# A change to a kernel

A Trainium2 kernel in Tile. Each change is traced through the code before it is run; then its result is given, and at the end why.

## The inputs

From the reference program:

~~~python
D_MODEL = 1024
BATCH = 1
SEQ = 256
DEPTH = 2
GRID_W = 64
CTX_LEN = 256
ROPE_THETA = 10000.0
NORM_EPS = 1e-6
LB_FLOOR = 1e-30
Q_BLOCK = 128
CHUNK = 64
DA_HEADS = 4
DA_QK_DIM = 64
DA_V_DIM = 2 * DA_QK_DIM
HG_HEADS = 4
HG_K_DIM = 64
HG_V_DIM = 64
GD_HEADS = 4
GD_K_DIM = 64
GD_V_DIM = 64
GD_CONV = 3
FFN_CONV = 3
D_FF = 2816
DA_QK_W = DA_HEADS * 2 * DA_QK_DIM
DA_V_W = DA_HEADS * DA_V_DIM
HG_K_W = HG_HEADS * HG_K_DIM
HG_V_W = HG_HEADS * HG_V_DIM
GD_K_W = GD_HEADS * GD_K_DIM
GD_V_W = GD_HEADS * GD_V_DIM
MIX_W = DA_V_W + HG_V_W + GD_V_W
IN_SPLIT = (DA_QK_W, DA_QK_W, DA_V_W, HG_K_W, HG_V_W, 2 * HG_K_W, HG_V_W,
            2 * GD_K_W + GD_V_W, 2 * GD_HEADS, 2 * GD_HEADS, GD_V_W)
IN_COLS = sum(IN_SPLIT)
F32 = jnp.float32
kernel_name = "hybrid_diffattn_hgrn2_gdn_convffn_dit"
_drawn_inputs = setup_inputs
def setup_inputs(seed: int = 0) -> dict:
    key = jax.random.key(seed)
    ks = jax.random.split(key, 24)
    def nrm(k, shape, s):
        return jax.random.normal(k, shape, F32) * s
    dt = jnp.exp(jax.random.uniform(ks[15], (DEPTH, 2, GD_HEADS), F32, math.log(1e-3), math.log(1e-1)))
    return {
        'x': nrm(ks[0], (BATCH, SEQ, D_MODEL), 1.0),
        'c': nrm(ks[1], (BATCH, D_MODEL), 1.0),
        'ctx': nrm(ks[2], (BATCH, CTX_LEN, D_MODEL), 1.0),
        'c_ctx': nrm(ks[3], (D_MODEL,), 1.0),
        'ada_w': nrm(ks[4], (DEPTH, D_MODEL, 6 * D_MODEL), 0.5 * D_MODEL ** -0.5),
        'ada_b': nrm(ks[5], (DEPTH, 6 * D_MODEL), 0.01),
        'norm_g': 1.0 + nrm(ks[6], (DEPTH, 4, D_MODEL), 0.02),
        'w_in': nrm(ks[7], (DEPTH, D_MODEL, IN_COLS), D_MODEL ** -0.5),
        'w_out': nrm(ks[8], (DEPTH, MIX_W, D_MODEL), MIX_W ** -0.5),
        'da_lambda': nrm(ks[9], (DEPTH, 4, DA_QK_DIM), 0.1),
        'da_subln_g': 1.0 + nrm(ks[10], (DEPTH, DA_V_DIM), 0.02),
        'hg_lb_logits': nrm(ks[11], (DEPTH, 2, HG_K_W), 0.1),
        'hg_norm_g': 1.0 + nrm(ks[12], (DEPTH, HG_V_DIM), 0.02),
        'gd_conv_w': nrm(ks[13], (DEPTH, GD_CONV, 2 * GD_K_W + GD_V_W), GD_CONV ** -0.5),
        'gd_a_log': jnp.log(jax.random.uniform(ks[14], (DEPTH, 2, GD_HEADS), F32, 1.0, 16.0)),
        'gd_dt_bias': dt + jnp.log(-jnp.expm1(-dt)),
        'gd_norm_g': 1.0 + nrm(ks[16], (DEPTH, GD_V_DIM), 0.02),
        'ffn_w_up': nrm(ks[17], (DEPTH, D_MODEL, 2 * D_FF), D_MODEL ** -0.5),
        'ffn_conv_w': nrm(ks[18], (DEPTH, FFN_CONV, 2 * D_FF), FFN_CONV ** -0.5),
        'ffn_conv_b': nrm(ks[19], (DEPTH, 2 * D_FF), 0.01),
        'ffn_w_down': nrm(ks[20], (DEPTH, D_FF, D_MODEL), D_FF ** -0.5),
    }
def setup_inputs(seed=0):
    import zlib
    import numpy as np
    out = dict(_drawn_inputs(seed))
    spreads = {}
    factors = {'norm_g': 2.873,
     'da_lambda': 4.228,
     'da_subln_g': 8.0,
     'hg_lb_logits': 8.0,
     'hg_norm_g': 8.0,
     'gd_norm_g': 8.0,
     'ffn_conv_b': 8.0}
    for name, (base, spread) in spreads.items():
        noise = np.random.default_rng([zlib.crc32(name.encode()), seed]).standard_normal(out[name].shape)
        drawn = base * np.exp(spread * noise) if base else spread * noise
        out[name] = jnp.asarray(drawn.astype(out[name].dtype))
    for name, factor in factors.items():
        out[name] = (out[name] * factor).astype(out[name].dtype)
    return out
~~~

## The kernel

This version passes the check below. Parts that the changes do not touch are left out, as marked.

~~~python
import itertools
import math
from contextlib import ExitStack
import numpy as np
import concourse.bacc as bacc
import concourse.bass as bass
import concourse.tile as tile
from concourse import mybir
from concourse.bass_utils import run_bass_kernel_spmd
F32 = mybir.dt.float32
F32R = mybir.dt.float32r
U32 = mybir.dt.uint32
AF = mybir.ActivationFunctionType
ALU = mybir.AluOpType
AX = mybir.AxisListType
PSUM = bass.MemoryType.PSUM
P = 128
D = 1024
KT = 8
DEPTH = 2
NCTX = 256
NTOK = 512
DFF = 2816
GROUPS = [(0, 8), (8, 8), (16, 6)]
EPS = 1e-6
LEVELS = 6
SPLIT = 4
POOL_LO = 2
R2, RAW, WHI, WLO = 16, 3, 3, 3
UPS, HEAD = 6, 6
RATE = 110, 110, 60, 70, 28, 24
GD_Q, GD_K, GD_V, GD_G = 0, 2, 4, 6
HG_Q, HG_G, HG_F, HG_I = 8, 10, 12, 16
DA_K, DA_V, DA_Q = 18, 22, 26
N_IN = 30
def in_columns():
    base = np.cumsum([0, 512, 512, 512, 256, 256, 512, 256, 768, 8, 8, 256])
    daq, dak, dav, hgq, hgi, hgf, hgg, gdq, ga, gb, gdg = base[:11].tolist()
    starts = [gdq + 128 * i for i in range(6)] + [gdg, gdg + 128]
    starts += [hgq, hgq + 128, hgg, hgg + 128]
    starts += [hgf + 128 * i for i in range(4)] + [hgi, hgi + 128]
    starts += [dak + 128 * i for i in range(4)]
    starts += [dav + 128 * i for i in range(4)]
    starts += [daq + 128 * i for i in range(4)]
    ab = []
    for h2 in range(2):
        for kind in (ga, gb):
            for d in range(2):
                for hp in range(2):
                    ab.append(kind + d * 4 + hp * 2 + h2)
    return starts, ab
V_OFF = {}
_n = 0
for _name, _w in (("g", 32), ("adab", 48), ("subln", 1), ("lbl", 4), ("hgn", 1), ("gdn", 1),
                  ("cw", 18), ("fw", 132), ("fb", 44), ("alog", 4), ("dt", 4)):
    V_OFF[_name] = (_n, _w)
    _n += _w
V_N = _n
C_OFF = {}
_n = 0
for _name, _w in (("ident", 128), ("ones", 128), ("bones", 128), ("lf", 128), ("lb", 128),
                  ("perm", 128), ("i64", 64), ("inc2", 128), ("ninc2", 128), ("pstr2", 128),
                  ("hgm", 6 * 64), ("cos", 256), ("sin", 256), ("eps", 1), ("one", 1)):
    C_OFF[_name] = (_n, _w)
    _n += _w
C_N = _n
def constants():
    c = np.zeros((P, C_N), np.float32)
    def put(name, a):
        o, w = C_OFF[name]
        c[:, o:o + w] = a
    i = np.arange(P)
    put("ident", np.eye(P))
    put("ones", 1.0)
    same = (i[:, None] // 64) == (i[None] // 64)
    put("bones", same)
    put("lf", same & (i[:, None] <= i[None]))
    put("lb", same & (i[:, None] >= i[None]))
    pm = np.zeros((P, P))
    for m in range(2):
        for d in range(32):
            pm[m * 64 + d + 32, m * 64 + d] = -1.0
            pm[m * 64 + d, m * 64 + d + 32] = 1.0
    put("perm", pm)
    r, j = i[:, None] % 64, np.arange(64)[None]
    put("i64", r == j)
    big = np.float32(1e30)
    inc = np.concatenate([j >= r, j <= r], 1)
    strict = np.concatenate([j < r, j > r], 1)
    inc, strict = (np.concatenate([t[:, 64:], t[:, :64]], 1) for t in (inc, strict))
    put("inc2", inc)
    put("ninc2", -big * ~inc)
    put("pstr2", big * ~strict)
    hg = []
    for lev in range(LEVELS):
        b = 1 << lev
        sib = (r // (2 * b)) == (j // (2 * b))
        rl, jl = (r // b) % 2 == 0, (j // b) % 2 == 0
        hg.append(sib & (rl != jl))
    put("hgm", np.concatenate(hg, 1))
    n_freq = 16
    freq = np.float32(10000.0) ** (-np.arange(n_freq, dtype=np.float32) / np.float32(n_freq))
    tok = np.arange(256)
    ang = np.concatenate([(tok // 64).astype(np.float32)[:, None] * freq, (tok % 64).astype(np.float32)[:, None] * freq], -1)
    put("cos", np.cos(ang.T)[i % 32])
    put("sin", np.sin(ang.T)[i % 32])
    put("eps", EPS)
    put("one", 1.0)
    return c
TABLES = {"le": "natural_log_exp_and_others", "silu": "silu_and_others", "sig": "sigmoid_and_others"}
def order_of(d):
    return list(range(8)) if d == 0 else [3, 2, 1, 0, 7, 6, 5, 4]
class Kernel:
    def __init__(self, ctx, tc, I, out, dbg=None):
        self.tc, self.nc, self.I, self.out, self.dbg = tc, tc.nc, I, out, dbg
        self.table, self.table_ins, self.members, self.prev_members = None, None, [], []
        E = ctx.enter_context
        self.cp = E(tc.tile_pool(name="cp", bufs=1))
        self.pool = E(tc.tile_pool(name="pool", bufs=1))
        self.ps = {n: E(tc.tile_pool(name=f"ps{n}", bufs=b, space=PSUM)) for n, b in (("d", 2), ("a", 2), ("g", 2), ("h", 2))}
        self.BUFS = {"h": 8, "g": 5, "fk": 4, "qk": 5, "kq": 2, "r2": R2, "d2": 3, "g2": 3, "h2": 4, "hv": 1, "raw": RAW, "whi": WHI, "wlo": WLO}
        self.uid = 0
        self.ring = itertools.cycle(["g"] * 5 + ["kq"] * 2 + ["fk"] * 4)
        self.memo, self.mod = {}, {}
    def nm(self, s):
        self.uid += 1
        return f"{s}_{self.uid}"
    def pg(self, tag, name, dtype=F32):
        return self.pool.tile([P, 1024], dtype, tag=tag, bufs=self.BUFS[tag], name=self.nm(name))
    def tmp(self, tag, name):
        return self.pool.tile([P, 512], F32, tag=tag, bufs=self.BUFS[tag], name=self.nm(name))
    def alt(self, n):
        return self.nc.gpsimd if n % POOL_LO == 1 else self.nc.vector
    def halves(self, tag, name):
        t = self.pg(tag, name)
        return [t[:, :512], t[:, 512:]]
    def small(self, tag, w, bufs=2):
        return self.pool.tile([P, w], F32, tag=f"s{tag}", bufs=bufs, name=self.nm("s" + tag))
    def bank(self, p, name):
        return self.ps[p].tile([P, 512], F32, tag="b", name=self.nm(name))
    def dump(self, name, ap):
        if self.dbg is not None and name in self.dbg:
            self.nc.sync.dma_start(self.dbg[name], ap)
    def _dep(self, ins, names):
        x = getattr(ins, "ins", ins)
        for n in names:
            self.tc.add_manual_dep(
                x, n, mybir.DependencyInfo(mybir.DependencyClass.NoSync, mybir.DependencyReason.DATA), reason="table order")
        return x.name
    def tables(self, want):
        if self.table == want:
            return
        ins = self.nc.scalar.preload_act_table_set(TABLES[want])
        names = list(self.members)
        if self.table_ins is not None:
            names.append(self.table_ins)
        self.table_ins = self._dep(ins, names)
        self.members = []
        self.table = want
    def act(self, out, in_, func, scale=1.0, bias=None, accum_out=None):
        want = {AF.Exp: "le", AF.Ln: "le", AF.Silu: "silu", AF.Sigmoid: "sig"}.get(func)
        kw = {}
        if bias is not None:
            kw["bias"] = bias
        if accum_out is not None:
            kw["accum_out"] = accum_out
        if want is not None:
            self.tables(want)
        ins = self.nc.scalar.activation(out, in_, func, scale=scale, **kw)
        if want is not None:
            self.members.append(self._dep(ins, [self.table_ins]))
        return ins
    def load_consts(self):
        nc = self.nc
        self.c = self.cp.tile([P, C_N], F32, name="consts")
        self.v = [self.cp.tile([P, V_N], F32, name=f"vec{l}") for l in range(DEPTH)]
        self.cT = self.cp.tile([P, KT, 2], F32, name="cT")
        self.cs = self.cp.tile([P, KT, 32], F32, name="cs")
        nc.sync.dma_start(self.cT, self.I["cT"])
        nc.sync.dma_start(self.c, self.I["consts"])
        nc.sync.dma_start(self.v[0], self.I["vec"][0])
        self.load_x(0)
        nc.vector.memset(self.cs, 0.0)
        self.act(self.cs[:, :, 0:2], self.cT, AF.Silu)
    def load_x(self, ly):
        self.x = []
        for k in range(KT):
            t = self.tmp("r2", "x")
            if ly == 0:
                self.nc.sync.dma_start(t, self.I["xT"][:, k, :])
            else:
                self.nc.sync.dma_start(t[:, NCTX:], self.xs[:, k, :])
            self.x.append(t)
    def C(self, name, a=0, b=None):
        o, w = C_OFF[name]
        return self.c[:, o + a:o + (w if b is None else b)]
    def V(self, ly, name, a=0, b=None):
        o, w = V_OFF[name]
        return self.v[ly][:, o + a:o + (w if b is None else b)]
    def load_raw(self, src, cols):
        raw = self.pg("raw", "raw")
        self.nc.sync.dma_start(raw[:, :cols], src)
        return raw
    def wload(self, src, kg=8, m=128, eng=None):
        nc = self.nc
        cols = kg * m
        raw = self.load_raw(src, cols)
        hi = self.pg("whi", "whi", F32R)
        lo = self.pg("wlo", "wlo", F32R)
        nc.scalar.copy(hi[:, :cols], raw[:, :cols])
        (eng or nc.vector).tensor_sub(lo[:, :cols], raw[:, :cols], hi[:, :cols].bitcast(F32))
        view = lambda t: t[:, :cols].rearrange("p (k m) -> p k m", m=m)
        return view(hi), view(lo)
    def dense(self, ps, w, acts, lo, hi, start=True, stop=True):
        nc = self.nc
        wh, wl = w
        n = len(acts)
        for k in range(n):
            ah, al = acts[k][:, 0, lo:hi], acts[k][:, 1, lo:hi]
            nc.tensor.matmul(ps, wh[:, k, :], ah, start=start and k == 0, stop=False)
            nc.tensor.matmul(ps, wl[:, k, :], ah, start=False, stop=False)
            nc.tensor.matmul(ps, wh[:, k, :], al, start=False, stop=stop and k == n - 1)
    def dense_gen(self, ps, w, acts, lo, hi):
        nc = self.nc
        wh, wl = w
        n = len(acts)
        for k in range(n):
            ah, al = acts[k][:, 0, lo:hi], acts[k][:, 1, lo:hi]
            nc.tensor.matmul(ps, wh[:, k, :], ah, start=k == 0, stop=False)
            nc.tensor.matmul(ps, wl[:, k, :], ah, start=False, stop=False)
            nc.tensor.matmul(ps, wh[:, k, :], al, start=False, stop=k == n - 1)
            if k % 3 == 2:
                yield
    def split_act(self, page, src, lo, hi, eng="v"):
        self.nc.scalar.copy(page[:, 0, lo:hi], src)
        e = self.nc.vector if eng == "v" else self.nc.gpsimd
        e.tensor_sub(page[:, 1, lo:hi], src, page[:, 0, lo:hi].bitcast(F32))
    def act_page(self, tag, name):
        return self.pg(tag, name, F32R).rearrange("p (s t) -> p s t", s=2)
    def ada(self, ly, blocks):
        nc = self.nc
        if ly not in self.mod:
            self.mod[ly] = self.cp.tile([P, 48, 2], F32, name=f"mod{ly}")
        mod = self.mod[ly]
        for j in blocks:
            ps = self.bank("d", "ada")
            for kc in range(4):
                w = self.load_raw(self.I["ada_w"][ly, j, kc], 1024).rearrange("p (k n) -> p k n", k=2)
                for kk in range(2):
                    k = 2 * kc + kk
                    g = k % 4
                    nc.tensor.matmul(ps[32 * g:32 * g + 32, :], self.cs[:, k, :], w[:, kk, :], start=k < 4, stop=k >= 4,
                                     tile_position=(0, 32 * g))
            st = self.tmp("d2", "adas")
            nc.vector.tensor_copy(st, ps)
            ps2 = self.bank("d", "ada2")
            for i in range(4):
                nc.tensor.transpose(ps2[:, 128 * i:128 * i + 128], st[:, i * 128:(i + 1) * 128], self.C("ident"))
            sm = self.small("adr", 8)
            nc.vector.reduce_sum(sm, ps2.rearrange("p (a g s) -> p a s g", a=4, g=4)[:, :, 0:2, :], axis=AX.X)
            nc.vector.tensor_tensor(
                mod[:, 4 * j:4 * j + 4, :], sm.rearrange("p (a s) -> p a s", s=2),
                self.V(ly, "adab", 4 * j, 4 * j + 4).unsqueeze(2).to_broadcast([P, 4, 2]), ALU.add)
    def ada_col(self, ly, piece, k, s):
        return self.mod[ly][:, piece * 8 + k, s:s + 1]
    def ada_scale(self, ly, which, half):
        key = "sc", ly, which, half
        if key not in self.memo:
            t = self.cp.tile([P, 4, 2], F32, name=f"sc{ly}_{which}_{half}")
            c = 8 * (1 if which == 0 else 4) + 4 * half
            g = self.V(ly, "g", 16 * which + 4 * half, 16 * which + 4 * half + 4).unsqueeze(2).to_broadcast([P, 4, 2])
            self.nc.vector.scalar_tensor_tensor(t, self.mod[ly][:, c:c + 4, :], 1.0, g, ALU.add, ALU.mult)
            self.memo[key] = t
        return self.memo[key]
    def ada_gate(self, ly, which):
        if ("gt", ly, which) not in self.memo:
            t = self.cp.tile([P, 8, 2], F32, name=f"gt{ly}_{which}")
            piece = 2 if which == 0 else 5
            g = self.V(ly, "g", 16 * which + 8, 16 * which + 16).unsqueeze(2).to_broadcast([P, 8, 2])
            self.nc.vector.tensor_tensor(t, self.mod[ly][:, piece * 8:piece * 8 + 8, :], g, ALU.mult)
            self.memo["gt", ly, which] = t
        return self.memo["gt", ly, which]
    def streams(self, lo):
        return [(s, 256 * s, 256 * s + 256) for s in range(2) if 256 * s >= lo]
    def sumsq_begin(self):
        return self.bank("a", "ss")
    def sumsq_add(self, ps, k, src, a, b):
        sq = self.tmp("g2", "sq")
        self.nc.scalar.activation(sq[:, a:b], src, AF.Square)
        g = k % 4
        self.nc.tensor.matmul(ps[32 * g:32 * g + 32, a:b], self.C("ones", 0, 32), sq[:, a:b], start=k < 4, stop=k >= 4,
                              tile_position=(0, 32 * g))
    def sumsq_end(self, ps, a, b):
        nc = self.nc
        s1 = self.tmp("h2", "ss1")
        nc.vector.tensor_copy(s1[:, a:b], ps[:, a:b])
        ps2 = self.bank("a", "ss2")
        nc.tensor.matmul(ps2[:, a:b], self.C("ones"), s1[:, a:b], start=True, stop=True)
        r = self.tmp("h2", "rstd")
        self.act(s1[:, a:b], ps2[:, a:b], AF.Ln, scale=1.0 / (32 * D), bias=self.C("eps"))
        self.act(r[:, a:b], s1[:, a:b], AF.Exp, scale=-0.5)
        return r
    def norm_x(self, a, b):
        ps = self.sumsq_begin()
        for k in range(KT):
            self.sumsq_add(ps, k, self.x[k][:, a:b], a, b)
        r = self.sumsq_end(ps, a, b)
        return r
    def norm_mod(self, ly, which, pages, k, r, a, b):
        nc = self.nc
        A = self.ada_scale(ly, which, k // 4)
        t = self.tmp("d2", "xn")
        for s, c, d in self.streams(a):
            if c < b:
                B = self.ada_col(ly, 0 if which == 0 else 3, k, s)
                nc.vector.scalar_tensor_tensor(t[:, c:d], self.x[k][:, c:d], A[:, k % 4, s:s + 1], r[:, c:d], ALU.mult, ALU.mult)
                hi, lo = pages[k][:, 0, c:d], pages[k][:, 1, c:d]
                nc.scalar.activation(hi, t[:, c:d], AF.Identity, bias=B)
                nc.vector.scalar_tensor_tensor(lo, t[:, c:d], B, hi.bitcast(F32), ALU.add, ALU.subtract)
    def norm_all(self, ly, which, pages, a, b):
        r = self.norm_x(a, b)
        for k in range(KT):
            self.norm_mod(ly, which, pages, k, r, a, b)
            yield
    def new_pages(self):
        return [self.act_page("h", "h") for k in range(KT)]
    def residual(self, ly, which, ys, ss, s, a, b):
        nc = self.nc
        r = self.sumsq_end(ss, a, b)
        G = self.ada_gate(ly, which)
        for k in range(KT):
            t = self.tmp("d2", "rs")
            e = nc.gpsimd if k % 2 else nc.vector
            e.tensor_mul(t[:, a:b], ys[k][:, a:b], r[:, a:b])
            nc.vector.scalar_tensor_tensor(self.x[k][:, a:b], t[:, a:b], G[:, k, s:s + 1], self.x[k][:, a:b], ALU.mult, ALU.add)
            yield
    def conv3(self, dst, ps, w3, bias):
        nc = self.nc
        n = dst.shape[1] // 256
        if bias is None:
            nc.scalar.activation(dst, ps, AF.Copy, scale=w3[1])
        else:
            nc.scalar.activation(dst, ps, AF.Identity, scale=w3[1], bias=bias)
        dv = dst.rearrange("p (s t) -> p s t", s=n)
        pv = ps.rearrange("p (s t) -> p s t", s=n)
        nc.vector.scalar_tensor_tensor(dv[:, :, 1:], pv[:, :, :255], w3[0], dv[:, :, 1:], ALU.mult, ALU.add)
        nc.vector.scalar_tensor_tensor(dv[:, :, :255], pv[:, :, 1:], w3[2], dv[:, :, :255], ALU.mult, ALU.add)
    def proj_copy(self, ly, idx, hT, lo, dst):
        w = self.wload(self.I["w_in"][ly, idx], 8, 128)
        ps = self.bank("d", "in")
        yield from self.dense_gen(ps[:, lo:], w, hT, lo, NTOK)
        self.evac(idx, dst[:, lo:], ps[:, lo:])
        yield
    def evac(self, idx, dst, src):
        if idx % 2:
            self.nc.scalar.copy(dst, src)
        else:
            self.nc.vector.tensor_copy(dst, src)
    def proj_part(self, ly, idx, hT, a, b, dst, bank="d"):
        w = self.wload(self.I["w_in"][ly, idx], 8, 128, self.alt(idx) if b - a == 256 else None)
        ps = self.bank(bank, "in")
        yield from self.dense_gen(ps[:, a:b], w, hT, a, b)
        if idx < GD_G:
            self.conv3(dst[:, a:b], ps[:, a:b], [self.V(ly, "cw", 3 * idx + j, 3 * idx + j + 1) for j in range(3)], None)
        else:
            self.evac(idx, dst[:, a:b], ps[:, a:b])
        yield
# ... lines 368 to 381 left out
    def bmm(self, pv, L, R, items):
        for n, c in enumerate(items):
            l, r = L(c), R(c)
            for h in (0, 64):
                self.nc.tensor.matmul(pv[h:h + 64, n], l[h:h + 64], r[h:h + 64], start=True, stop=True)
# ... lines 387 to 403 left out
    def gdn_gates(self, ly, ab):
# ... lines 405 to 436 left out
        ps = self.bank("g", "gc")
        pg = ps[:, 0:64]
        lv = la.rearrange("p (q s c) -> p q s c", s=2, c=4)
        nc.tensor.matmul(pg[:, 0:16].rearrange("p (q c) -> p q c", c=4), self.C("lb"), lv[:, :, 0, :], start=True, stop=True)
        nc.tensor.matmul(pg[:, 16:32].rearrange("p (q c) -> p q c", c=4), self.C("lf"), lv[:, :, 1, :], start=True, stop=True)
        nc.tensor.matmul(pg[:, 32:64], self.C("bones"), la, start=True, stop=True)
        gc = self.small("gc", 32)
        nc.vector.tensor_copy(gc.rearrange("p (q s c) -> p s q c", s=2, c=4), pg[:, 0:32].rearrange("p (s q c) -> p s q c", s=2, c=4))
        kd = self.small("kd", 32)
        nc.vector.tensor_tensor(kd, pg[:, 32:64], gc, ALU.subtract)
        nc.vector.tensor_scalar(kd, kd, 0.0, None, ALU.min)
        self.act(kd, kd, AF.Exp)
        be = self.small("be", 32)
# ... lines 450 to 452 left out
    def gdn(self, ly, hp, G, kq, v, last, res):
        nc = self.nc
        k, q = kq[:, 0, :], kq[:, 1, :]
        o = None
        ck = lambda t: t.rearrange("p (c t) -> p c t", t=64)
# ... lines 458 to 468 left out
        for hf in range(2):
# ... lines 470 to 475 left out
            kc, qc, vc = (ck(t[:, 256 * hf:256 * hf + 256]) for t in (k, q, v))
            pA, pB = self.pg("g", "gA"), self.pg("g", "gB")
            E1, X = pA[:, 0:512], pA[:, 512:1024]
            eG, tok = pB[:, 0:512], pB[:, 512:1024]
# ... lines 480 to 496 left out
            N = X[:, 0:256]
# ... lines 498 to 501 left out
            for c in range(4):
                a = 256 * hf + 64 * c
                for h in (0, 64):
                    nc.tensor.matmul(pkv[h:h + 64, c, 0:n2, :], k[h:h + 64, a:a + 64], kq[h:h + 64, 0:n2, a:a + 64], start=True, stop=True)
            nc.vector.tensor_tensor(ck(N), ck(N), pkv[:, :, 0, :], ALU.mult)
            if out:
# ... lines 508 to 515 left out
            qe, SC = ck(eG), ck(E1)
            pC = self.pg("g", "gC")
            MT, Mx, mtx = pC[:, 0:512], pC[:, 512:768], pC[:, 768:1024]
            nc.scalar.copy(ck(MT), self.C("i64").unsqueeze(1).to_broadcast([P, 8, 64]))
            Nv, MTv = ck(N), ck(MT)
            for lev in range(LEVELS):
                b = 1 << lev
                def joint(c0, c1, bit0):
                    ap = MT[:, 256 * bit0 + 64 * c0:256 * bit0 + 64 * c0 + 1]
                    return bass.AP(tensor=ap.tensor, offset=ap.offset,
                                   ap=[list(ap.ap[0]), [2 * b, (c1 - c0) * 32 // b], [b + (256 if bit0 == 0 else -256), 2], [1, b]])
# ... lines 527 to 546 left out
                yield
            pF = self.pg("g", "gF")
            bk, bv = pF[:, 0:512], pF[:, 512:1024]
            U, wT, kt, Sst = X, pC[:, 512:1024], bk, MT
            def scaled(dst, src, n):
                nc.gpsimd.tensor_tensor(s4(dst), two(src), sel(n).rearrange("p (s c) -> p s c", s=2).unsqueeze(3).to_broadcast([P, 2, 4, 64]), ALU.mult)
# ... lines 553 to 564 left out
            def pair(t, i):
                ap = t[:, 64 * (3 - i):64 * (3 - i) + 1]
                return bass.AP(tensor=ap.tensor, offset=ap.offset, ap=[list(ap.ap[0]), [64 + 128 * i, 2], [1, 64]])
# ... lines 568 to 609 left out
    def hgrn_lb(self):
# ... lines 611 to 623 left out
        for ly in range(DEPTH):
            lb = self.cp.tile([P, 4], F32, name=f"lb{ly}")
            om = self.cp.tile([P, 4], F32, name=f"om{ly}")
            fl = self.cp.tile([P, 4], F32, name=f"fl{ly}")
# ... lines 628 to 635 left out
    def hgrn_gates(self, ly, z):
# ... lines 637 to 639 left out
        for hp in range(2):
            F2 = self.pg("fk", "F2").rearrange("p (s t) -> p s t", s=2)
            K2 = self.pg("fk", "K2").rearrange("p (s t) -> p s t", s=2)
            for d in range(2):
                j = d * 2 + hp
# ... lines 645 to 651 left out
    def hgrn(self, ly, hp, FK, hi, q, gate, last, res):
# ... lines 653 to 662 left out
        hgm = self.C("hgm").rearrange("p (l t) -> p l t", t=64)
        Q2 = self.pg("h", "Q2").rearrange("p (s t) -> p s t", s=2)
        kd = self.tmp("h2", "kd")
        nc.gpsimd.tensor_add(kd[:, lo:], K2[:, 0, lo:], K2[:, 1, lo:])
        nc.vector.tensor_tensor(Q2[:, :, lo:], F2[:, :, lo:], q[:, lo:].unsqueeze(1).to_broadcast([P, 2, nt]), ALU.mult)
        T2 = self.pg("h", "T2")
        Tl = [F2]
        off = 0
# ... lines 671 to 678 left out
        def scores(kk, qq):
            ps = self.bank("h", "hs")
            self.bmm(wk(ps)[:, w0:], kk, qq, range(w0, 8))
            return ps
# ... lines 683 to 685 left out
        for lev in range(LEVELS):
            b = 1 << lev
            nb = 512 // b
            def joint(t, a, e):
                ap = t[:, 0, a:e]
                return bass.AP(tensor=ap.tensor, offset=ap.offset,
                               ap=[list(ap.ap[0]), [2 * b, (e - a) // (2 * b)], [512 + b, 2], [1, b]])
# ... lines 693 to 697 left out
            T = Tl[lev]
            def tot(a, first):
                s0, i0, step = (0, 2 * (a // (2 * b)) + 1, nb - 1) if first else (1, 2 * (a // (2 * b)) + 1, -nb - 1)
                ap = T[:, s0, i0:i0 + 1]
                return bass.AP(tensor=ap.tensor, offset=ap.offset,
                               ap=[list(ap.ap[0]), [2, (NTOK - a) // (2 * b)], [step, 2], [0, b]])
# ... lines 704 to 706 left out
        Tw = Tl[6]
        Sv = self.pg("h", "hst").rearrange("p (d w e) -> p d w e", d=2, e=64)
        kt = self.pg("h", "hkt").rearrange("p (d w e) -> p d w e", d=2, e=64)
        for d in range(2):
            self.relay("h", kt[:, d].rearrange("p w e -> p (w e)"), [(K2[:, d, :], 0, NTOK)])
# ... lines 712 to 737 left out
        yield
        res[4 + hp] = self.head_end(o, self.V(ly, "hgn"), gate, 1.0 / 64, self.C("bones"), lo, "h", "h2", "fk")
        yield
    def da_lambda(self, ly):
# ... lines 742 to 751 left out
        nl = self.cp.tile([P, 1], F32, name=f"nlam{ly}")
        nc.vector.tensor_sub(nl, s[:, 1:2], s[:, 0:1])
        nc.vector.tensor_scalar(nl, nl, -lam_init, None, ALU.add)
        gs = self.cp.tile([P, 1], F32, name=f"subg{ly}")
        nc.vector.tensor_scalar(gs, self.V(ly, "subln"), 1.0 - lam_init, None, ALU.mult)
        return nl, gs
    def da_values(self, dv):
        ps = self.bank("a", "vt")
        for tt in range(4):
            self.nc.tensor.transpose(ps[:, 128 * tt:128 * tt + 128], dv[:, 128 * tt:128 * tt + 128], self.C("ident"))
        vt = self.pool.tile([P, 512], F32, tag="vt", bufs=2, name=self.nm("vt"))
        self.nc.scalar.copy(vt, ps)
        return vt
    def rope(self, t):
        nc = self.nc
        t = t[:, NCTX:]
        ps = self.bank("a", "rope")
        nc.tensor.matmul(ps[:, :256], self.C("perm"), t, start=True, stop=True)
        r = self.tmp("d2", "rope")[:, :256]
        nc.vector.tensor_tensor(r, ps[:, :256], self.C("sin"), ALU.mult)
        nc.vector.tensor_tensor(t, t, self.C("cos"), ALU.mult)
        nc.vector.tensor_tensor(t, t, r, ALU.add)
    def da(self, ly, h, q, k, vt, nl, gs, last, res):
        nc = self.nc
        lo = NCTX if last else 0
        o = self.tmp("r2", "do")
        for s, a, b in self.streams(lo):
            nk = 2 if s == 0 else 4
            wts = []
            for qt in range(2):
                e, rc = [], []
                for m in range(2):
                    ps = self.bank("a", "sc")
                    nc.tensor.matmul(ps[:, :128 * nk], q[64 * m:64 * m + 64, a + 128 * qt:a + 128 * qt + 128],
                                     k[64 * m:64 * m + 64, :128 * nk], start=True, stop=True)
                    mx = self.small("mx", 1, 4)
                    nc.vector.reduce_max(mx, ps[:, :128 * nk], axis=AX.X)
                    nc.vector.tensor_scalar(mx, mx, -0.125, None, ALU.mult)
                    em = self.tmp("d2", "em")[:, :128 * nk]
                    sm = self.small("sm", 1, 4)
                    self.act(em, ps[:, :128 * nk], AF.Exp, scale=0.125, bias=mx, accum_out=sm)
                    nc.vector.reciprocal(sm, sm)
                    e.append(em)
                    rc.append(sm)
                nc.vector.tensor_tensor(rc[1], rc[1], nl, ALU.mult)
                nc.vector.tensor_scalar(e[0], e[0], rc[0], None, ALU.mult)
                nc.vector.scalar_tensor_tensor(e[0], e[1], rc[1], e[0], ALU.mult, ALU.add)
                yield
                pt = self.bank("a", "wt")
                for kk in range(nk):
                    nc.tensor.transpose(pt[:, 128 * kk:128 * kk + 128], e[0][:, 128 * kk:128 * kk + 128], self.C("ident"))
                wt = self.tmp("r2", "wt")
                nc.scalar.copy(wt[:, :128 * nk], pt[:, :128 * nk])
                wts.append(wt)
                yield
            po = self.bank("a", "do")
            for qt in range(2):
                for kk in range(nk):
                    nc.tensor.matmul(po[:, 128 * qt:128 * qt + 128], vt[:, 128 * kk:128 * kk + 128], wts[qt][:, 128 * kk:128 * kk + 128],
                                     start=kk == 0, stop=kk == nk - 1)
            nc.scalar.copy(o[:, a:b], po[:, :256])
            yield
        res[h] = self.head_end(o, gs, None, 1.0 / 128, self.C("ones"), lo, "a", "r2", "qk")
        yield
    def weave(self, *lists, until=None):
        gens = [[g, n, 0.0] for g, n in lists]
        stop = lists[until][0] if until is not None else None
        while gens:
            x = min(gens, key=lambda x: x[2])
            try:
                next(x[0])
                x[2] += 1.0 / x[1]
            except StopIteration:
                gens.remove(x)
                if x[0] is stop:
                    return
    def mixers(self, ly, hT, last, pending):
        nc = self.nc
        qlo = NCTX if last else 0
        ab = self.tmp("r2", "ab")
        kq = [self.pg("kq", "kq").rearrange("p (s t) -> p s t", s=2) for hp in range(2)]
        gv = [self.tmp("r2", "gv") for hp in range(2)]
        gg, hg, hq = [[None] * 2 for i in range(3)]
        hf = [None] * 4
        R = {}
        tiles = []
        for hp in range(2):
            tiles += [(GD_K + hp, kq[hp][:, 0, :]), (GD_Q + hp, kq[hp][:, 1, :]), (GD_V + hp, gv[hp])]
        late = [(base + i, (l, i)) for base, l, n in ((HG_F, hf, 4), (HG_Q, hq, 2), (HG_G, hg, 2), (GD_G, gg, 2)) for i in range(n)]
        banks = iter("aahh" if ly == 0 else "")
        def part(idx, dst, a, b, bank="d"):
            if a >= qlo or idx // 2 not in (GD_Q // 2, GD_G // 2, HG_Q // 2, HG_G // 2):
                if isinstance(dst, tuple):
                    l, i = dst
                    if l[i] is None:
                        l[i] = self.tmp("r2", "raw")
                    dst = l[i]
                yield from self.proj_part(ly, idx, hT, a, b, dst, bank)
        def head(a, b, more):
            w = self.wload(self.I["w_ab"][ly], 8, 16)
            ps = self.bank("g", "ab")
            self.dense(ps[0:16, a:b], w, hT, a, b)
            nc.vector.tensor_copy(ab[0:16, a:b], ps[0:16, a:b])
            yield
            for n, (idx, dst) in enumerate(tiles + more):
                yield from part(idx, dst, a, b, "d" if n < 2 else next(banks, "d"))
        def tail():
            for n, (idx, dst) in enumerate(late):
                yield from part(idx, dst, NCTX if last and n < 4 else qlo if n >= 4 else 0, NTOK)
        if last:
            self.weave((head(0, NCTX, late[:4]), HEAD * 3), (pending, 16))
            self.weave((head(NCTX, NTOK, []), 1))
        else:
            self.weave((head(0, NTOK, []), 1))
        for idx, dst in tiles:
            l = qlo if idx // 2 == GD_Q // 2 else 0
            self.act(dst[:, l:], dst[:, l:], AF.Silu)
        G = self.gdn_gates(ly, ab)
        nl, gs = self.da_lambda(ly)
        mix = {}
        def gd():
            for hp in range(2):
                go = {}
                yield from self.gdn(ly, hp, G, kq[hp], gv[hp], last, go)
                mix[6 + hp] = self.head_end(go[hp], self.V(ly, "gdn"), gg[hp], 1.0 / 64, self.C("bones"), qlo, "g", "r2", "g")
                yield
        gd = gd()
        self.weave((tail(), 30), (gd, RATE[5]), until=0)
        for t in hq + hg + gg:
            self.act(t[:, qlo:], t[:, qlo:], AF.Silu)
        FK = self.hgrn_gates(ly, hf)
        vts = {}
        def in_proj():
            seq = [("hi", HG_I, i, 0) for i in range(2)]
            for i in range(4):
                seq += [("dk", DA_K, i, 0), ("dv", DA_V, i, 0), ("dq", DA_Q, i, qlo)]
            for n, base, i, lo in seq:
                if n == "dk":
                    page = self.pg("qk", "qk")
                t = {"dk": lambda: page[:, :512], "dq": lambda: page[:, 512:]}.get(n, lambda: self.tmp("r2", "raw"))()
                yield from self.proj_copy(ly, base + i, hT, lo, t)
                if n in ("dk", "dq"):
                    self.rope(t)
                elif n == "dv":
                    vts[i] = self.da_values(t)
                R[n, i] = t
            R["done"] = True
        def hgr():
            while "done" not in R:
                yield
            for hp in range(2):
                yield from self.hgrn(ly, hp, FK[hp], R["hi", hp], hq[hp], hg[hp], last, mix)
        def att():
            for h in range(4):
                while ("dq", h) not in R:
                    yield
                yield from self.da(ly, h, R["dq", h], R["dk", h], vts[h], nl, gs, last, mix)
        gens = [(in_proj(), RATE[0]), (gd, RATE[1]), (hgr(), RATE[2]), (att(), RATE[3])]
        if ly == 0:
            gens.append((self.ada_gen([(0, j) for j in range(4, 12)] + [(1, j) for j in range(12)]), RATE[4]))
        self.weave(*gens)
        return [mix[i] for i in range(8)]
    def ada_gen(self, blocks):
        for ly, j in blocks:
            self.ada(ly, [j])
            yield
    def out_proj(self, ly, mix, ss, a, b):
        for m in range(KT):
            w = self.wload(self.I["w_out"][ly, m], eng=self.alt(m))
            ps = self.bank("d", "op")
            self.dense(ps[:, a:b], w, mix, a, b)
            self.nc.vector.tensor_copy(self.ys[m][:, a:b], ps[:, a:b])
            self.sumsq_add(ss, m, ps[:, a:b], a, b)
            yield
    def sub_end(self, ly, which, ss, s, a, b, pages):
        yield from self.residual(ly, which, self.ys, ss, s, a, b)
        if pages is not None:
            yield from self.norm_all(ly + which, 1 - which, pages, a, b)
    def sub_layer(self, ly, which, lo, work, pages):
        chain = None
        for s, a, b in self.streams(lo):
            ss = self.sumsq_begin()
            gens = [(work(ss, a, b), KT)]
            if chain is not None:
                gens.append((chain, 16))
            self.weave(*gens)
            chain = self.sub_end(ly, which, ss, s, a, b, pages)
        return chain
    def ffn_up(self, ly, f, half, hT, a, b, u):
        ft = half * 22 + f
        w = self.wload(self.I["w_up"][ly, ft], eng=self.alt(half) if b - a == 256 else None)
        ps = self.bank("d", "up")
        self.dense(ps[:, a:b], w, hT, a, b)
        self.conv3(u[:, a:b], ps[:, a:b], [self.V(ly, "fw", 3 * ft + j, 3 * ft + j + 1) for j in range(3)],
                   self.V(ly, "fb", ft, ft + 1))
    def ffn_gate(self, us, lo):
        self.act(us[0][:, lo:], us[0][:, lo:], AF.Silu)
        self.nc.gpsimd.tensor_mul(us[0][:, lo:], us[0][:, lo:], us[1][:, lo:])
        page = self.act_page(next(self.ring), "gT")
        self.split_act(page, us[0][:, lo:], lo, NTOK, "g")
        return page
    def ffn(self, ly, hT, lo, pending):
        nc = self.nc
        ys = None
        if lo:
            self.weave((pending, 1))
        for gi, (f0, fn) in enumerate(GROUPS):
            gT = []
            f = f0
            if gi == 0 and lo == 0:
                us = [self.halves("qk", "u") for i in range(SPLIT)]
                def part(a, b):
                    for i in range(SPLIT):
                        for half in range(2):
                            self.ffn_up(ly, i, half, hT, a, b, us[i][half])
                            yield
                self.weave((part(0, NCTX), UPS), (pending, 16))
                self.weave((part(NCTX, NTOK), 1))
                gT = [self.ffn_gate(u, lo) for u in us]
                f = SPLIT
            for f in range(f, f0 + fn):
                us = self.halves("qk", "u")
                for half in range(2):
                    self.ffn_up(ly, f, half, hT, lo, NTOK, us[half])
                gT.append(self.ffn_gate(us, lo))
            if ys is None:
                ys = self.ys = [self.tmp("r2", "yf") for m in range(KT)]
            def down(ss, a, b):
                for m in range(KT):
                    w = self.wload(self.I[f"w_down{gi}"][ly, m], fn, eng=self.alt(m) if b - a == 256 else None)
                    ps = self.bank("d", "dn")
                    self.dense(ps[:, a:b], w, gT, a, b)
                    if gi == 0:
                        nc.vector.tensor_copy(ys[m][:, a:b], ps[:, a:b])
                    else:
                        nc.vector.tensor_tensor(ys[m][:, a:b], ys[m][:, a:b], ps[:, a:b], ALU.add)
                    if ss is not None:
                        self.sumsq_add(ss, m, ys[m][:, a:b], a, b)
                    yield
            if gi < len(GROUPS) - 1:
                self.weave((down(None, lo, NTOK), 1))
            else:
                pages = self.new_pages() if ly == 0 else None
                return pages, self.sub_layer(ly, 1, lo, down, pages)
    def run(self):
        nc = self.nc
        self.xs = nc.dram_tensor("x_spill", (P, KT, 256), F32, kind="Internal").ap()
        self.load_consts()
        r = self.norm_x(0, NTOK)
        hT = self.new_pages()
        for h in range(2):
            self.ada(0, [h, h + 2])
            for k in range(4 * h, 4 * h + 4):
                self.norm_mod(0, 0, hT, k, r, 0, NTOK)
        nc.sync.dma_start(self.v[1], self.I["vec"][1])
        self.hgrn_lb()
        pending = None
        for ly in range(DEPTH):
            last = ly == DEPTH - 1
            lo = NCTX if last else 0
            if ly:
                pending = self.spill(pending)
            mix = self.mixers(ly, hT, last, pending)
            self.load_x(ly)
            for i, p in enumerate(mix):
                self.dump(f"mix{i}_{ly}", p.bitcast(F32))
            hT = self.new_pages()
            self.ys = [self.tmp("r2", "y") for m in range(KT)]
            pending = self.sub_layer(ly, 0, lo, lambda ss, a, b: self.out_proj(ly, mix, ss, a, b), hT)
            hT, pending = self.ffn(ly, hT, lo, pending)
        for k, _ in enumerate(pending):
            nc.sync.dma_start(self.out[:, k, :], self.x[k][:, NCTX:])
    def spill(self, chain):
        for n, _ in enumerate(chain):
            if n < KT:
                self.nc.sync.dma_start(self.xs[:, n, :], self.x[n][:, NCTX:])
            yield
def pack(inp):
    f = lambda a: np.ascontiguousarray(np.asarray(a, dtype=np.float32))
    A = {}
    x, ctx = f(inp["x"])[0], f(inp["ctx"])[0]
    tok = np.concatenate([ctx, x], 0)
    A["xT"] = f(tok.reshape(NTOK, KT, P).transpose(2, 1, 0))
    cc = np.stack([f(inp["c_ctx"]), f(inp["c"])[0]], -1)
    A["cT"] = f(cc.reshape(KT, P, 2).transpose(1, 0, 2))
    A["consts"] = constants()
    starts, ab = in_columns()
    w = f(inp["w_in"]).reshape(DEPTH, KT, P, -1)
    A["w_in"] = f(np.stack([w[..., s:s + 128] for s in starts], 1).transpose(0, 1, 3, 2, 4)).reshape(DEPTH, N_IN, P, 1024)
    A["w_ab"] = f(w[..., ab].transpose(0, 2, 1, 3)).reshape(DEPTH, P, 128)
    w = f(inp["w_out"]).reshape(DEPTH, KT, P, KT, P)
    A["w_out"] = f(w.transpose(0, 3, 2, 1, 4)).reshape(DEPTH, KT, P, 1024)
    w = f(inp["ffn_w_up"]).reshape(DEPTH, KT, P, 44, P)
    A["w_up"] = f(w.transpose(0, 3, 2, 1, 4)).reshape(DEPTH, 44, P, 1024)
    w = f(inp["ffn_w_down"]).reshape(DEPTH, 22, P, KT, P)
    for gi, (f0, fn) in enumerate(GROUPS):
        A[f"w_down{gi}"] = f(w[:, f0:f0 + fn].transpose(0, 3, 2, 1, 4)).reshape(DEPTH, KT, P, fn * P)
    w = f(inp["ada_w"]).reshape(DEPTH, 4, 2, P, 12, 512)
    A["ada_w"] = f(w.transpose(0, 4, 1, 3, 2, 5)).reshape(DEPTH, 12, 4, P, 1024)
    v = np.zeros((DEPTH, P, V_N), np.float32)
    def put(ly, name, a):
        o, wd = V_OFF[name]
        v[ly, :, o:o + wd] = a
    cols = lambda a: np.asarray(a).reshape(-1, P).T
    for ly in range(DEPTH):
        put(ly, "g", cols(inp["norm_g"][ly]))
        put(ly, "adab", cols(inp["ada_b"][ly]))
        put(ly, "subln", cols(inp["da_subln_g"][ly]))
        put(ly, "lbl", cols(inp["hg_lb_logits"][ly]))
        put(ly, "hgn", np.tile(np.asarray(inp["hg_norm_g"][ly]), 2)[:, None])
        put(ly, "gdn", np.tile(np.asarray(inp["gd_norm_g"][ly]), 2)[:, None])
        put(ly, "cw", np.asarray(inp["gd_conv_w"][ly]).reshape(3, 6, P).transpose(2, 1, 0).reshape(P, 18))
        put(ly, "fw", np.asarray(inp["ffn_conv_w"][ly]).reshape(3, 44, P).transpose(2, 1, 0).reshape(P, 132))
        put(ly, "fb", cols(inp["ffn_conv_b"][ly]))
        for name, src in (("alog", "gd_a_log"), ("dt", "gd_dt_bias")):
            a = np.asarray(inp[src][ly]).reshape(2, 2, 2)
            put(ly, name, np.concatenate([np.broadcast_to(a[:, :, h2].reshape(1, 4), (64, 4)) for h2 in range(2)], 0))
    A["vec"] = v
    A["lam"] = f(np.broadcast_to(f(inp["da_lambda"]).reshape(DEPTH, 1, 256), (DEPTH, P, 256)))
    return A
def build(nc, tc, I, out, dbg=None):
    with ExitStack() as ctx:
        Kernel(ctx, tc, I, out, dbg).run()
def kernel(**inputs):
    arrays = pack(inputs)
    nc = bacc.Bacc("TRN2", target_bir_lowering=False, num_devices=1)
    I = {n: nc.dram_tensor(n, a.shape, mybir.dt.from_np(a.dtype), kind="ExternalInput").ap() for n, a in arrays.items()}
    out = nc.dram_tensor("outT", (P, KT, 256), F32, kind="ExternalOutput").ap()
    with tile.TileContext(nc) as tc:
        build(nc, tc, I, out)
    r = run_bass_kernel_spmd(nc, [arrays], core_ids=[0])
    y = r.results[0]["outT"]
    return np.ascontiguousarray(np.transpose(y, (2, 1, 0))).reshape(1, 256, D)
~~~

## The check

Each version is built for the chip and then run in the instruction-level simulator with its race detector on. The run must end, and the outputs must be finite and agree with the reference within bounds. A version can fail by a data race, a semaphore race, a deadlock, NaN or inf, wrong values, a read of memory that it has not written, or a refusal by the build. The simulator fills memory that was never written with NaN and refuses most reads of bytes that still belong to an earlier tile. Tile gives a tile its slot at its first write; tiles of one tag take their slots in the order in which the code first writes them, while other ready work may be reordered; a deadlock over slots is found when the kernel is built.

## Change 1, to the kernel above

~~~diff
--- before.py
+++ after.py
@@ -26,7 +26,8 @@
 LEVELS = 6
 SPLIT = 4
 POOL_LO = 2
-R2, RAW, WHI, WLO = 16, 3, 3, 3
+XRAW = 2
+R2, RAW, WHI, WLO = 16, 4, 3, 2
 UPS, HEAD = 6, 6
 RATE = 110, 110, 60, 70, 28, 24
 GD_Q, GD_K, GD_V, GD_G = 0, 2, 4, 6
@@ -122,6 +123,7 @@
         self.uid = 0
         self.ring = itertools.cycle(["g"] * 5 + ["kq"] * 2 + ["fk"] * 4)
         self.memo, self.mod = {}, {}
+        self.more_raw()
     def nm(self, s):
         self.uid += 1
         return f"{s}_{self.uid}"
@@ -129,6 +131,8 @@
         return self.pool.tile([P, 1024], dtype, tag=tag, bufs=self.BUFS[tag], name=self.nm(name))
     def tmp(self, tag, name):
         return self.pool.tile([P, 512], F32, tag=tag, bufs=self.BUFS[tag], name=self.nm(name))
+    def more_raw(self, tag=None):
+        self.raws = itertools.cycle(["raw"] * RAW + ([tag] * XRAW if tag else []))
     def alt(self, n):
         return self.nc.gpsimd if n % POOL_LO == 1 else self.nc.vector
     def halves(self, tag, name):
@@ -198,7 +202,7 @@
         o, w = V_OFF[name]
         return self.v[ly][:, o + a:o + (w if b is None else b)]
     def load_raw(self, src, cols):
-        raw = self.pg("raw", "raw")
+        raw = self.pg(next(self.raws), "raw")
         self.nc.sync.dma_start(raw[:, :cols], src)
         return raw
     def wload(self, src, kg=8, m=128, eng=None):
@@ -859,8 +863,10 @@
             for n, (idx, dst) in enumerate(late):
                 yield from part(idx, dst, NCTX if last and n < 4 else qlo if n >= 4 else 0, NTOK)
         if last:
+            self.more_raw("g")
             self.weave((head(0, NCTX, late[:4]), HEAD * 3), (pending, 16))
             self.weave((head(NCTX, NTOK, []), 1))
+            self.more_raw()
         else:
             self.weave((head(0, NTOK, []), 1))
         for idx, dst in tiles:
@@ -965,8 +971,10 @@
                         for half in range(2):
                             self.ffn_up(ly, i, half, hT, a, b, us[i][half])
                             yield
+                self.more_raw("fk")
                 self.weave((part(0, NCTX), UPS), (pending, 16))
                 self.weave((part(NCTX, NTOK), 1))
+                self.more_raw()
                 gT = [self.ffn_gate(u, lo) for u in us]
                 f = SPLIT
             for f in range(f, f0 + fn):
@@ -991,6 +999,7 @@
             if gi < len(GROUPS) - 1:
                 self.weave((down(None, lo, NTOK), 1))
             else:
+                self.more_raw("g")
                 pages = self.new_pages() if ly == 0 else None
                 return pages, self.sub_layer(ly, 1, lo, down, pages)
     def run(self):
@@ -1017,6 +1026,7 @@
                 self.dump(f"mix{i}_{ly}", p.bitcast(F32))
             hT = self.new_pages()
             self.ys = [self.tmp("r2", "y") for m in range(KT)]
+            self.more_raw("kq")
             pending = self.sub_layer(ly, 0, lo, lambda ss, a, b: self.out_proj(ly, mix, ss, a, b), hT)
             hT, pending = self.ffn(ly, hT, lo, pending)
         for k, _ in enumerate(pending):
~~~

### Trace

1. The hunks in order.
 - Constants: `XRAW = 2`; RAW 3 to 4, WLO 3 to 2. Tags `raw` and `wlo`.
 - `__init__`: `self.more_raw()` after the ring is set up.
 - `more_raw`: sets `self.raws` to a cycle of RAW times `"raw"` plus XRAW times a borrowed tag.
 - `load_raw`: the page tag is now `next(self.raws)`.
 - `mixers`, `last` only: borrows `g` around the two `head` weaves, then resets.
 - `ffn`: borrows `fk` around the two `part` weaves, then resets. Both lines stand inside `if gi == 0 and lo == 0:`.
 - `ffn`, last group: borrows `g`, with no reset.
 - `run`: borrows `kq` before the `out_proj` sub-layer of each layer, with no reset.

2. Space and operands. A page is `[P, 1024]` of 4-byte elements, 4096 bytes per partition. `raw` grows by 4096 and `wlo` shrinks by 4096, so the sum is unchanged. Every borrowed tag comes from `pg`, so its slots have that same size. The DMA writes `raw[:, :cols]` with cols at most 1024, and each reader takes the same columns (ada loads 1024 and reads 1024). The reading instructions are the same ones, on SBUF. `self.BUFS` has all of `raw`, `g`, `kq` and `fk`, and is set before `more_raw()` runs. Nothing here goes wrong.

3. Do two `wlo` slots suffice? `wload` writes `lo`, and `dense` or `dense_gen` reads it until its last `matmul(ps, wl[:, k, :], ...)`. Each woven set has at most one generator that calls `wload` (`head`, `tail`, `in_proj`, `part`, `down` or `out_proj`). `ada` calls `load_raw` only. In each of them the matmuls of one weight are emitted before the next `wload`. A third `lo` therefore waits for matmuls that depend on nothing later. Two slots serve.

4. Layer 0 mixers. `more_raw()` from `__init__` is in force, so the tags are `raw` only, with four slots. A raw page is read by the copy and the subtraction, or by ada matmuls, all emitted before the next load of the same generator. A fifth load waits on readers that can proceed.

5. Layer 0 `out_proj` with `kq`. There are two streams of 8 loads, numbers 0 to 15; those with number mod 6 in {4, 5} take `kq`: 4, 5, 10, 11. The two `kq` slots held `kq[hp]` for `gdn`. `mix` consists of pages that `head_end` was asked for under `qk`, `fk` and `g`, none under `kq`. The `gdn` generators ran out in `self.weave(*gens)` before `mixers` returned, and no later printed line reads `kq[hp]`. Load 4 waits only for earlier work.

6. Layer 0 `ffn`, first group, with `fk`. `part(0, NCTX)` and `part(NCTX, NTOK)` make 8 loads each, with `fk` at 4, 5, 10, 11. `fk` has 4 slots; `mix[4]` and `mix[5]` may hold two. Their readers are the `out_proj` matmuls, all emitted in the second stream's weave before `ffn` starts. The pending chain is `residual` and `norm_all`, which read `ys`, `x` and `h` pages. No load is held by something that needs it. Then `more_raw()` resets.

7. The ring in layer 0. `ffn_gate` takes `next(self.ring)`: 5 `g`, 2 `kq`, 4 `fk`, 11 in all. Group 0 takes 8: `g` ×5, `kq` ×2, `fk` ×1. Group 1 takes 8: `fk` ×3, `g` ×5. Group 2 takes 6: `kq` ×2, `fk` ×4. The total is 22, two full turns, so layer 1 starts again at `g`.
 - While group 0 and 1 run in layer 0, the loads are `raw` only, so gate pages compete with no load.
 - Group 2's `down` borrows `g`; the `g` pages of group 1 were last read by group 1's `down`, emitted earlier. It closes.

8. Layer 1 mixers. `more_raw("g")` covers `head(0, NCTX, late[:4])` and `head(NCTX, NTOK, [])`. No gate page of `g` is live: layer 0's last group uses `kq` and `fk`. `gdn` asks for its `g` pages later, after the reset, and the borrowed pages are read by their own split instructions. It closes.

9. Layer 1 `run`: `self.more_raw("kq")` starts a fresh cycle: raw, raw, raw, raw, kq, kq. Here `lo = NCTX`, so `streams(lo)` gives one stream, and `out_proj` makes loads 0 to 7, with 4 and 5 in `kq`. Those are read at once and freed.

10. Layer 1 `ffn`, group 0: which tags do the loads take? `if gi == 0 and lo == 0:` is false with lo = 256, so neither `more_raw("fk")` nor `more_raw()` is reached. The only call before `for f in range(f, f0 + fn)` was the `"kq"` one, and it still governs. Loads of `ffn_up` for feature f are numbers 8+2f and 9+2f.
 - f=0: 8, 9, mod 6 = 2, 3: `raw`.
 - f=1: 10, 11, mod 6 = 4, 5: `kq`, both free. Read and freed.
 - f=4: 16, 17: `kq`, again freed.
 - f=5: 18, 19: `raw`. The gate page gT[5] is the ring's sixth: `kq`.
 - f=6: 20, 21: `raw`. gT[6] is `kq`. Both slots of `kq` now hold gate pages.
 - f=7: 22, 23, mod 6 = 4, 5: `kq`, both.

11. Can load 22 get a slot? Its `dma_start` is the tile's first write, and `kq` has 2 bufs. First writes of one tag follow code order, so load 22 comes after gT[5] and gT[6]. Those two are read by `self.dense(ps[:, a:b], w, gT, a, b)` in `down`, for m = 0 to 7, and are released only after the last of these. In each m the sum runs over all 8 pages; matmuls with gT[7] end the chain, and the copy into `ys[m]` comes after it, so with two `d` banks a later m gets its bank only once an earlier m's matmuls with gT[7] are done. gT[7] is written by `ffn_gate(us, lo)` from the f=7 `us`, which need the matmuls on the weights of loads 22 and 23. So load 22 waits for gT[5], gT[5] waits for the last `down` matmuls, these wait for gT[7], and gT[7] waits for load 22. This is a closed cycle with no other source of a `kq` slot. Reordering ready work cannot help, since nothing in the cycle becomes ready.

12. Could left-out lines move the count? The cycle is re-created in `run` after `mixers` returned, and `out_proj`, `residual`, `norm_all` and `ffn_up` are printed in full. The count 22 does not depend on hidden lines. The printed users of `self.ring` are `ffn_gate` alone.

13. The rest of layer 1, briefly. Group 0's `down` would also draw `kq` (loads 24 onward) while gT[5] and gT[6] live, a second case of the same wait. Group 2 switches to `g`, which is free there.

14. Weighing. No unordered access or unwritten read showed up in the places traced, since Tile orders slot reuse; space is unchanged. The slot cycle at layer 1, f=7 holds on every schedule and should be met while the kernel is being built, ahead of any simulation. The forecast is a deadlock over the `kq` slots.

Verdict before the run: it deadlocks (chance of passing: 3 in 100).

### Result

The version deadlocked.

~~~text
DeadlockException: Deadlock detected!
Tile raw_2214_12834 (needed by I-12835, InstDMACopy from kernel.py::206) is waiting for a slot of tag 'raw' of pool 'pool' (bufs=4); all of that tag's slots are held by raw_2190_12642, raw_2194_12674, raw_2198_12706, raw_2202_12738.
Tile raw_2173_12561 (needed by I-12562, InstDMACopy from kernel.py::206) is waiting for a slot of tag 'kq' of pool 'pool' (bufs=2); all of that tag's slots are held by gT_2161_12483, gT_2171_12557.
If the tiles on a line above must be live at the same time, raise bufs= for their tag or give some of them another tag.
  line 1090, in kernel: with tile.TileContext(nc) as tc:
~~~

## Trying a fix

Steps 10 and 11 found this. `raw_2173_12561` is load 22; `gT_2161_12483` and `gT_2171_12557` are gT[5] and gT[6] in both `kq` slots. The `raw` line, `raw_2214_12834`, is load 30, stuck behind it. The `kq` loan must end with the `out_proj` sub-layer.

~~~diff
--- before.py
+++ after.py
@@ -1029,4 +1029,5 @@
             self.more_raw("kq")
             pending = self.sub_layer(ly, 0, lo, lambda ss, a, b: self.out_proj(ly, mix, ss, a, b), hT)
+            self.more_raw()
             hT, pending = self.ffn(ly, hT, lo, pending)
         for k, _ in enumerate(pending):
~~~

`sub_layer` has emitted every `out_proj` load when it returns, so the reset leaves those loans intact. Layer 1's groups 0 and 1 then load into `raw` alone, and gate pages meet no load in `kq`. Layer 0 still takes `fk` afterwards, and both last groups take `g`, whose gate pages were last read earlier. Space is unchanged. The remaining risk is a fault behind the deadlock, such as the two `wlo` slots or left-out users of `g`; it looks small. Chance of passing: 90 in 100.

The patched version passed the check.

The run confirms that the one reset removes the slot cycle, and that the two `wlo` slots and the loans of `kq`, `fk` and `g` pass the check together; no loan was tested alone, and the patched version was not run on a chip. The patch cures the fault. It gives up the leftover `kq` pages for layer 1's `ffn` loads before the last `down`. No other printed loan needs mending.

## Why change 1 failed

The rule that decides the case is that tiles of one tag are first written in code order; it comes from the check's description. That a gate page keeps its slot while readers are still to come is seen in the holders that the message lists. Before the change, `self.pg("raw", "raw")` never touched `kq`.

On a chip. The build stops while the instructions are being ordered, so no program exists and nothing reaches a chip.

The trace in hindsight. The deciding steps 10 and 11 hold. Step 7 is false in "While group 0 and 1 run in layer 0, the loads are `raw` only": loads 4, 5, 10 and 11 of group 0's two `part` weaves go to `fk`, as step 6 says. Only the later features and both `down` calls use `raw` alone. Step 6 places all readers of `mix[4]` and `mix[5]` in the second stream's weave; the first stream's weave emits those for its own columns, also before `ffn`, so the step's conclusion stands.

Step 13's second case is real, but its `kq` loads are 28 and 29; loads 24 to 27 are `raw`. The patched version lacks it, since its reset precedes group 0. Step 13's "Group 2 switches to `g`" holds for group 2's `down` alone: `more_raw("g")` stands after the feature loop. In the failing version group 2's features would still draw `kq`, and loads 64 and 65 would meet its first two gate pages there. The patched version's reset covers those too.

Step 5's account of `mix` and `kq` rested partly on left-out `head_end` lines; the pass of the patched version supports it.

To carry over. When a change lets short-lived loads borrow a tag that also holds long-lived pages, follow the borrowing state through every branch, including the layer where the block with the reset is skipped. Count which load first meets a full set of held slots, and ask whether any of those slots can be freed without that load.
